# A change to a kernel

A Trainium2 kernel in raw Bass. Each change is traced through the code before it is run; then its result is given, and at the end why.

## The inputs

From the reference program:

~~~python
D_MODEL = 1024
BATCH = 1
SEQ = 1024
DEPTH = 2
CHUNK = 64
Q_BLOCK = 2 * CHUNK
N_MIXERS = 2
CONV_WIDTH = 3
MIX_WIDTH = D_MODEL
SB_HEADS = 16
SB_HEAD_DIM = MIX_WIDTH // SB_HEADS
N_MEM = 256
MEM_HEADS = 4
MEM_HEAD_DIM = 128
MEM_WIDTH = MEM_HEADS * MEM_HEAD_DIM
IN_WIDTH = 3 * MIX_WIDTH + MEM_WIDTH
OUT_WIDTH = MIX_WIDTH + MEM_WIDTH
D_FF = -(-(8 * D_MODEL) // (3 * 256)) * 256
N_CONV_LAYERS = (DEPTH + N_MIXERS - 1) // N_MIXERS
EPS = 1e-6
kernel_name = "hybrid_shortconv_stickbreaking_memxattn"
_drawn_inputs = setup_inputs
def setup_inputs(seed: int = 0) -> dict:
    key = jax.random.key(seed)
    ks = jax.random.split(key, 13)
    f32 = jnp.float32
    x = jax.random.normal(ks[0], (BATCH, SEQ, D_MODEL), f32)
    mem = jax.random.normal(ks[1], (BATCH, N_MEM, D_MODEL), f32)
    w_in = jax.random.normal(ks[2], (DEPTH, D_MODEL, IN_WIDTH), f32) * D_MODEL ** -0.5
    w_out = jax.random.normal(ks[3], (DEPTH, OUT_WIDTH, D_MODEL), f32) * OUT_WIDTH ** -0.5
    w_mem_kv = jax.random.normal(ks[4], (DEPTH, D_MODEL, 2 * MEM_WIDTH), f32) * D_MODEL ** -0.5
    w_conv = jax.random.normal(ks[5], (N_CONV_LAYERS, CONV_WIDTH, MIX_WIDTH), f32) * CONV_WIDTH ** -0.5
    w_ffn_in = jax.random.normal(ks[6], (DEPTH, D_MODEL, 2 * D_FF), f32) * D_MODEL ** -0.5
    w_ffn_out = jax.random.normal(ks[7], (DEPTH, D_FF, D_MODEL), f32) * D_FF ** -0.5
    g_mix = 1.0 + 0.02 * jax.random.normal(ks[8], (DEPTH, D_MODEL), f32)
    g_mem = 1.0 + 0.02 * jax.random.normal(ks[9], (DEPTH, D_MODEL), f32)
    g_ffn = 1.0 + 0.02 * jax.random.normal(ks[10], (DEPTH, D_MODEL), f32)
    g_q = 1.0 + 0.02 * jax.random.normal(ks[11], (DEPTH, MEM_HEAD_DIM), f32)
    g_k = 1.0 + 0.02 * jax.random.normal(ks[12], (DEPTH, MEM_HEAD_DIM), f32)
    return {"x": x, "mem": mem, "w_in": w_in, "w_out": w_out, "w_mem_kv": w_mem_kv,
            "w_conv": w_conv, "w_ffn_in": w_ffn_in, "w_ffn_out": w_ffn_out,
            "g_mix": g_mix, "g_mem": g_mem, "g_ffn": g_ffn, "g_q": g_q, "g_k": g_k}
def setup_inputs(seed=0):
    import zlib
    import numpy as np
    out = dict(_drawn_inputs(seed))
    spreads = {}
    factors = {'g_mem': 8.0, 'g_ffn': 3.366, 'g_q': 8.0, 'g_k': 8.0}
    for name, (base, spread) in spreads.items():
        noise = np.random.default_rng([zlib.crc32(name.encode()), seed]).standard_normal(out[name].shape)
        drawn = base * np.exp(spread * noise) if base else spread * noise
        out[name] = __import__('jax').numpy.asarray(drawn.astype(out[name].dtype))
    for name, factor in factors.items():
        out[name] = (out[name] * factor).astype(out[name].dtype)
    return out
~~~

## The kernel

This version passes the check below. Parts that the changes do not touch are left out, as marked.

~~~python
from contextlib import ExitStack
import numpy as np
import concourse.bass as bass
from concourse import mybir
F32 = mybir.dt.float32
F32R = mybir.dt.float32r
ALU = mybir.AluOpType
ACT = mybir.ActivationFunctionType
AX_X = mybir.AxisListType.X
P = 128
SEQ, DM, LAYERS = 1024, 1024, 2
KB = DM // P
HALF = 512
NMEM, MHEADS = 256, 4
SHEAD = 64
FF = 2816
FBLK = FF // P
FGROUPS = FBLK // 2
EPS = 1e-6
UCOLS = KB * P
WSLOTS = 3
# ... lines 22 to 29 left out
def pack_weights(w_in, w_out, w_mem_kv, w_ffn_in, w_ffn_out):
    def cols(w, c0, k0=0, kn=KB, n=P):
        return w[k0 * P:(k0 + kn) * P, c0:c0 + n].reshape(kn, P, n).transpose(1, 0, 2).reshape(P, kn * n)
    units = []
# ... lines 34 to 36 left out
    for i in range(LAYERS):
        units += [cols(w_in[i], 3 * DM + h * P) for h in range(MHEADS)]
        for b in range(KB):
            units += [cols(w_in[i], part * DM + b * P) for part in range(3)]
        for m in range(0, KB, 2):
            units += [cols(w_out[i], m * P), cols(w_out[i], (m + 1) * P),
                      cols(w_out[i], m * P, KB, MHEADS, 2 * P)]
# ... lines 44 to 54 stand in the diff
    u = f = v = 0
    for i in range(LAYERS):
        base["A", i] = (u, f, v)
        u, v = u + A_UNITS, v + A_UNITS
    for i in range(LAYERS):
        base["B", i] = (u, f, v)
# ... lines 61 to 69 left out
    with ExitStack() as ctx:
# ... lines 71 to 74 left out
        def place(name, shape, dt, offset=None):
            size = 4 * int(np.prod(shape[1:]))
            if offset is None:
                offset = cursor[0]
                cursor[0] += (size + 31) // 32 * 32
            assert offset + size <= arena_bytes, (name, offset, size, arena_bytes)
            return nc.alloc_sbuf_tensor_at(name, shape, dt, offset=arena_start + offset)
        def sem(name):
            return ctx.enter_context(nc.semaphore(name))
        x = place("x", [P, KB, SEQ], F32)
        xg_hi = place("xg_hi", [P, KB, SEQ], F32R)
        xg_lo = place("xg_lo", [P, KB, SEQ], F32R)
        raw = place("raw", [P, WSLOTS, UCOLS], F32)
        w_hi = place("w_hi", [P, WSLOTS, UCOLS], F32R)
        w_lo = place("w_lo", [P, WSLOTS, UCOLS], F32R)
# ... lines 90 to 96 left out
        taps = place("taps", [P, 3, KB], F32)
# ... lines 98 to 113 left out
        Z = cursor[0]
        K1 = 1024
        squares = [place(f"squares{i}", [P, 2, HALF], F32, Z + (36 if i == 0 else 48) * K1) for i in range(2)]
        diag = place("diag", [P, KB, P], F32, Z + 60 * K1)
        mem = place("mem", [P, KB, NMEM], F32, Z)
# ... lines 119 to 146 left out
        cy = place("cy", [P, SEQ + 2], F32, Z + 12 * K1)
        mix_f = place("mix_f", [P, KB, SEQ], F32, Z + 16 * K1 + 32)
# ... lines 149 to 159 left out
        tf = place("tf", [P, SEQ], F32, ME + 16 * K1)
        mx = place("mx", [P, KB, SEQ], F32, 64 * K1)
        me_hi = place("me_hi", [P, MHEADS, SEQ], F32R, Z)
        me_lo = place("me_lo", [P, MHEADS, SEQ], F32R, Z + 16 * K1 + 32)
        act_hi = place("act_hi", [P, 2, SEQ], F32R, Z)
# ... lines 165 to 170 stand in the diff
        d_kv = nc.dram_tensor("d_kv", (LAYERS, 4, P, MHEADS * NMEM), F32R, kind="Internal").ap()
        d_me = nc.dram_tensor("d_me", (P, MHEADS, SEQ), F32, kind="Internal").ap()
        d_mix = nc.dram_tensor("d_mix", (KB - 1, P, SEQ), F32, kind="Internal").ap()
# ... lines 174 to 180 stand in the diff
        w_hi_ready = sem("w_hi_ready")
        w_lo_ready = sem("w_lo_ready")
        w_used = sem("w_used")
        bank_full = sem("bank_full")
        evacuated = sem("evacuated")
# ... lines 186 to 235 left out
        conv_step = sem("conv_step")
# ... lines 237 to 248 left out
        o_sum_ready = sem("o_sum_ready")
# ... lines 250 to 257 left out
        mx_hi_ready = sem("mx_hi_ready")
        mx_lo_ready = sem("mx_lo_ready")
# ... lines 260 to 263 left out
        act_hi_ready = sem("act_hi_ready")
        act_lo_ready = sem("act_lo_ready")
        out_stored = sem("out_stored")
        block = ctx.enter_context(nc.Block())
        def fp(ap):
            return ap.bitcast(F32)
# ... lines 270 to 278 left out
        CHUNKS_BEFORE = [sum(j % 4 + 1 for j in range(it)) for it in range(9)]
        ITEMS, ROWS, CHUNKS = 8, 16, CHUNKS_BEFORE[8]
# ... lines 281 to 284 left out
        for it, counts in enumerate(FILL):
            for place_, n in enumerate(counts):
                for piece in range(6):
                    if steps < KB * (piece + 1) <= steps + n:
                        ENDS[it, place_] = piece
# ... lines 290 to 304 stand in the diff
                    sp.dma_start(raw[:, s, :], wpack[bass.ds(i * WSLOTS + s, 1)].rearrange("a p c -> (a p) c")
                                 ).then_inc(raw_landed[s], 16)
            v_end = base["end", LAYERS - 1][2] - 2 * KB
            for m in range(KB):
                sp.wait_ge(evacuated, v_end + 2 * m + 2)
                sp.dma_start(out[:, m, :], x[:, m, :]).then_inc(out_stored, 16)
            sp.wait_ge(out_stored, 16 * KB)
        @block.gpsimd
        def _(pool):
# ... lines 314 to 320 left out
            pool.affine_select(out=mask_f[:], in_=mask_f[:], compare_op=ALU.is_ge,
                               fill=0.0, base=0, pattern=[[1, 2 * P]], channel_multiplier=-1
                               ).then_inc(ident_steps, 1)
            pool.wait_ge(w_hi_ready, 3)
            for h in range(2):
                pool.dma_start(x[:, :, ln[h]], xT[:, :, ln[h]]).then_inc(x_in, 16)
            def add_squares(nu, m):
                for h in range(2):
# ... lines 329 to 334 left out
                    else:
                        pool.tensor_copy(R[:, ln[h]], squares[min(nu, 1)][:, h, :]).then_inc(acc_added, 1)
            for i in range(LAYERS):
# ... lines 338 to 340 left out
                pool.wait_ge(evacuated, base["A", i][2] + A_UNITS)
# ... lines 342 to 346 left out
            for i in range(LAYERS):
                if i > 0:
                    for m in range(KB):
                        add_squares(2 * i, m)
                    pool.wait_ge(evacuated, base["end", i - 1][2])
# ... lines 352 to 355 left out
                if i % 2 == 1:
# ... lines 357 to 362 left out
                    def weigh(row, par, r, t):
# ... lines 364 to 366 left out
                        pool.tensor_tensor(sig[:, par, r, 0:n - 1], sig[:, par, r, 0:n - 1],
                                           keep[:, par, r, 1:n], ALU.mult).then_inc(a_ready, 1)
                    def pair(hp, last):
                        for it in range(ITEMS):
# ... lines 371 to 373 left out
                            if not last:
                                rows = slice(it // 4 * SHEAD, (it // 4 + 1) * SHEAD)
                                toks = slice(it % 4 * 2 * P, (it % 4 + 1) * 2 * P)
                                pool.wait_ge(o_sum_ready, hp * ITEMS + (it + 1))
                                pool.dma_start(d_mix[bass.ds(hp, 1), rows, toks].rearrange("a p c -> (a p) c"),
                                               o_sum[rows, it % 2, :]).then_inc(so_stored[it % 2], 16)
                            elif it == 1:
                                for p in range(2):
                                    pool.wait_ge(so_stored[p], 16 * ITEMS // 2 * (KB - 1))
                                pool.wait_ge(w_used, base["E", i][0])
# ... lines 384 to 391 left out
        def _(act):
            def prep(u, more=0, rounds=0):
                s = u % WSLOTS
                if u >= UNITS:
                    return
                act.wait_ge(raw_landed[s], rounds * 16 + (u // WSLOTS + 1) * 16)
                if u >= WSLOTS:
                    act.wait_ge(w_used, more + (u - WSLOTS + 1))
                act.activation(w_hi[:, s, :], raw[:, s, :], ACT.Copy).then_inc(w_hi_ready, 1)
            def split(nu, m, h):
# ... lines 402 to 404 left out
                elif nu == 2:
                    act.wait_ge(evacuated, base["end", 0][2] - 2 * KB + 2 * m + h + 1)
                else:
                    act.wait_ge(evacuated, base["F", i][2])
                act.activation(xg_hi[:, m, ln[h]], x[:, m, ln[h]], ACT.Copy, scale=gain[:, g, i, m:m + 1]
                               ).then_inc(xg_hi_ready, 1)
            def square(nu, m):
                for h in range(2):
# ... lines 413 to 415 left out
                    act.activation(squares[min(nu, 1)][:, h, :], x[:, m, ln[h]], ACT.Square).then_inc(sq_ready, 1)
# ... lines 417 to 419 left out
            def norm_spread(nu):
                act.wait_ge(spread, nu + 1)
                act.activation(R[:], banks(4), ACT.Copy, scale=float(P)).then_inc(r_ready, 1)
# ... lines 423 to 434 stand in the diff
            act.wait_ge(mstat_full, 1)
            act.wait_ge(eps_made, 1)
            act.activation(mrt[:], ps[:, 4, 0:NMEM], ACT.Sqrt, bias=eps[:, 0:1]).then_inc(mroot_ready, 1)
            act.activation(mcol_t[:], ps[:, 5, 0:2], ACT.Sqrt, bias=eps[:, 0:1]).then_inc(mroot_ready, 1)
            for m in range(KB):
                act.activation(mg_hi[1][:, m, :], mem[:, m, :], ACT.Copy, scale=gain[:, 1, 1, m:m + 1]
                               ).then_inc(mg_hi_ready, 1)
            act.wait_ge(mr_ready, 2)
            def key_hi(i):
                act.wait_ge(kn_ready, i + 1)
                act.activation(ka_hi[:], kf[:], ACT.Copy).then_inc(ka_hi_ready, 1)
            for i in range(LAYERS):
                u0, f0, v0 = base["A", i]
# ... lines 448 to 456 left out
                act.wait_ge(evacuated, v0 + MHEADS)
                act.activation(ksq[:], kf[:], ACT.Square).then_inc(ksq_ready, 1)
                for g in range(2):
# ... lines 460 to 466 left out
                    act.wait_ge(w_used, u0 + MHEADS + 2 * g + 2)
                    if i > 0:
                        act.wait_ge(kv_stored, 64 * i)
                    for mb in range(2):
                        act.activation(va_hi[:, mb, g * 2 * P:(g + 1) * 2 * P], ps[:, 6 - 2 * g + mb, 0:2 * P],
                                       ACT.Copy, scale=mcol[:, mb:mb + 1]).then_inc(va_hi_ready, 1)
                act.wait_ge(kstat_full, i + 1)
                act.activation(root[:], ps[:, 6, 0:KB], ACT.Sqrt, bias=eps[:, 0:1]).then_inc(kroot_ready, 1)
            for i in range(LAYERS):
                u0, f0, v0 = base["B", i]
# ... lines 477 to 486 left out
                def query_half(h, half):
                    hd = MHEADS * i + h
                    if half == 0:
                        act.wait_ge(bank_full, f0 + h + 1)
                    else:
                        act.wait_ge(w_used, u0 + h + 1)
# ... lines 493 to 497 left out
                    act.activation(q_hi[:, h % 2, ln[half]], ps[:, b, :], ACT.Copy).then_inc(q_hi_ready, 1)
                    act.activation(qsq[:, h % 2, ln[half]], ps[:, b, :], ACT.Square).then_inc(qsq_ready, 1)
# ... lines 500 to 523 left out
                for n in range(BATCHES):
# ... lines 525 to 538 left out
                    for done in ([n - 1] if n > 0 else []) + ([n] if n == BATCHES - 1 else []):
                        act.wait_ge(mo_full, BATCHES * i + done + 1)
                        act.activation(me_f[:, done // 4, done % 4 * 2 * P:(done % 4 + 1) * 2 * P], ps[:, 2, 0:2 * P],
                                       ACT.Copy).then_inc(mo_ready, 1)
                u0, f0, v0 = base["C", i]
# ... lines 544 to 547 left out
                else:
# ... lines 549 to 554 left out
                    def project(hp, to, piece, b=7):
                        if piece in (1, 3):
                            act.wait_ge(evacuated, hp * 6 + (v0 + piece + 1))
                            dst = (sq_hi, sk_hi)[piece // 2]
                            act.activation(dst[:, to, :], tf[:], ACT.Copy).then_inc(sqk_hi_ready, 1)
                        if piece >= 6:
                            act.wait_ge(vT_full, hp * 2 + (piece - 5))
                            dst = sv[:, to, 4 * (piece - 6):4 * (piece - 5), :, 0:SHEAD]
                            act.activation(dst, ps[:, b, :].rearrange("p (b h c) -> p b h c", b=4, h=2), ACT.Copy
                                           ).then_inc(vT_hi_ready, 1)
                    def chunk(hp, it, c, first):
# ... lines 566 to 569 left out
                        act.activation(aT_hi[:, n % 2].rearrange("p a c -> p (a c)"), ps[:, 4 + n % 2, :],
                                       ACT.Copy).then_inc(aT_hi_ready, 1)
                    def pair(hp, par, last, first=False):
                        for it in range(ITEMS):
# ... lines 574 to 587 left out
                            if not (first and it == 0):
                                act.wait_ge(o_sum_ready, hp * ITEMS + it)
# ... lines 590 to 601 left out
                    pair(0, 0, False, first=True)
                    with act.Fori(0, KB // 2 - 1) as d:
                        pair(d * 2 + 1, 1, False)
                        pair(d * 2 + 2, 0, False)
                    pair(KB - 1, 1, True)
# ... lines 607 to 613 stand in the diff
                    act.wait_ge(o_sum_ready, ITEMS * KB)
# ... lines 615 to 623 stand in the diff
                for m in range(MHEADS):
                    act.activation(me_hi[:, m, :], me_f[:, m, :], ACT.Copy).then_inc(me_hi_ready, 1)
                prep(u0 + 3)
                prep(u0 + 4)
                with act.Fori(1, KB // 2) as pm:
                    for j in range(3):
                        prep(u0 + j + 2, pm * 3, pm)
                u0, f0, v0 = base["F", i]
                nu, a0 = 2 * i + 1, FBLK * i
# ... lines 633 to 636 left out
                prep(u0 + 2)
                prep(u0 + 3)
                norm_root(nu)
                norm_spread(nu)
# ... lines 641 to 656 stand in the diff
                    prep(n + 3, g * 6, g * 2)
                    silu(1, None, v + 4)
# ... lines 659 to 664 stand in the diff
                        split(nu + 1, m, h)
                    prep(base["end", i][0] + 1)
        @block.vector
        def _(dve):
            def prep(u, more=0, rounds=0):
                s = u % WSLOTS
                if u >= UNITS:
                    return
                dve.wait_ge(w_hi_ready, more + (u + 1))
                dve.tensor_tensor(w_lo[:, s, :], raw[:, s, :], fp(w_hi[:, s, :]), ALU.subtract
                                  ).then_inc(w_lo_ready, 1)
            def split(nu, m, h):
                i, g = nu // 2, 2 * (nu % 2)
                dve.wait_ge(xg_hi_ready, split_count(nu, m, h))
                dve.scalar_tensor_tensor(xg_lo[:, m, ln[h]], x[:, m, ln[h]], gain[:, g, i, m:m + 1],
                                         fp(xg_hi[:, m, ln[h]]), ALU.mult, ALU.subtract).then_inc(xg_lo_ready, 1)
# ... lines 681 to 686 left out
            def diagonal(dst, signal):
                dve.tensor_tensor(dst[:], ident[:].unsqueeze(1).to_broadcast([P, KB, P]),
                                  recip[:].unsqueeze(2).to_broadcast([P, KB, P]), ALU.mult).then_inc(signal, 1)
# ... lines 690 to 692 left out
            def scaled(dst, b, h):
                dve.tensor_tensor(dst, ps[:, b, :], R[:, ln[h]], ALU.mult).then_inc(evacuated, 1)
            dve.memset(eps[:], EPS).then_inc(eps_made, 1)
            dve.wait_ge(consts_in, 48)
            def memory_lo(i):
                for m in range(KB):
# ... lines 699 to 706 stand in the diff
            prep(2)
            dve.wait_ge(mroot_ready, 2)
            dve.reciprocal(mr[:], mrt[:]).then_inc(mr_ready, 1)
            dve.reciprocal(mcol[:], mcol_t[:]).then_inc(mr_ready, 1)
# ... lines 711 to 713 left out
            def normed_keys(i):
                dve.wait_ge(kspread, i + 1)
                dve.wait_ge(evacuated, base["A", i][2] + MHEADS)
# ... lines 717 to 721 left out
                dve.tensor_tensor(ka_lo[:], kf[:], fp(ka_hi[:]), ALU.subtract).then_inc(ka_lo_ready, 1)
                dve.wait_ge(ka_lo_ready, i + 1)
            for i in range(LAYERS):
                u0, f0, v0 = base["A", i]
                def keys_out(n):
                    dve.wait_ge(w_used, u0 + n + 1)
                    dve.tensor_tensor(kf[:, n * NMEM:(n + 1) * NMEM], ps[:, n, 0:NMEM], mr[:], ALU.mult
                                      ).then_inc(evacuated, 1)
# ... lines 730 to 741 left out
                for g in range(2):
# ... lines 743 to 747 left out
                    for mb in range(2):
                        dve.wait_ge(va_hi_ready, MHEADS * i + 2 * g + mb + 1)
                        cols = slice(g * 2 * P, (g + 1) * 2 * P)
                        dve.scalar_tensor_tensor(
                            va_lo[:, mb, cols], ps[:, 6 - 2 * g + mb, 0:2 * P], mcol[:, mb:mb + 1],
                            fp(va_hi[:, mb, cols]), ALU.mult, ALU.subtract).then_inc(evacuated, 1)
                reciprocals((kroot_ready, i + 1), i + 1)
                diagonal(kdiag, kdiag_ready)
            for i in range(LAYERS):
                u0, f0, v0 = base["B", i]
# ... lines 758 to 761 left out
                def query_half(h, half):
                    hd = MHEADS * i + h
                    dve.wait_ge(qsq_ready, 2 * hd + half + 1)
                    dve.tensor_tensor(q_lo[:, h % 2, ln[half]], ps[:, (6 if h == 1 else 0) + half, :],
                                      fp(q_hi[:, h % 2, ln[half]]), ALU.subtract).then_inc(evacuated, 1)
                def query_root(h):
# ... lines 768 to 776 left out
                    dve.tensor_tensor(rq_t[:], rq_v[:], y, ALU.mult).then_inc(rq_step, 1)
                    dve.wait_ge(rq_step, s0 + 2)
                    dve.tensor_tensor(rq_t[:], rq_t[:], y, ALU.mult).then_inc(rq_step, 1)
                    dve.wait_ge(rq_step, s0 + 3)
                    dve.tensor_scalar(rq_t[:], rq_t[:], -0.5, 1.5, ALU.mult, ALU.add).then_inc(rq_step, 1)
                    dve.wait_ge(rq_step, s0 + 4)
                    dve.tensor_tensor(y, y, rq_t[:], ALU.mult).then_inc(rq_ready, 1)
                    dve.wait_ge(rq_ready, hd + 1)
                def maxima(n):
# ... lines 786 to 795 left out
                    dve.scalar_tensor_tensor(nbias[:, b, :], smax[:, b, :], -1.0, rq[:, h % 2, tb:tb + 2],
                                             ALU.mult, ALU.mult).then_inc(nbias_ready, 1)
                def normalize(n):
# ... lines 799 to 804 left out
                    dve.tensor_tensor(prob[:, b], prob[:, b], rsums[:, b, :].unsqueeze(2).to_broadcast([P, 2, NMEM]),
                                      ALU.mult).then_inc(prob_ready, 1)
# ... lines 807 to 810 left out
                dve.tensor_scalar(eps_r2[:], ps[:, 5, 0:KB], EPS, EPS, ALU.add, ALU.mult).then_inc(eps_r2_ready, 1)
# ... lines 812 to 819 left out
                for n in range(BATCHES):
# ... lines 821 to 832 left out
                    dve.tensor_tensor(pT_lo[:, b].rearrange("p a c -> p (a c)"), ps[:, 6 + b, :],
                                      fp(pT_hi[:, b].rearrange("p a c -> p (a c)")), ALU.subtract
                                      ).then_inc(pT_lo_ready, 1)
                u0, f0, v0 = base["C", i]
# ... lines 837 to 843 stand in the diff
                            for h in range(2):
                                if h == 0:
                                    dve.wait_ge(bank_full, b * 3 + (f0 + j + 1))
# ... lines 847 to 864 stand in the diff
                        dve.wait_ge(keep_ready, row + 1)
                        k = keep[:, par, r, 0:n][:, ::-1]
                        dve.tensor_tensor_scan(k, k, k, 1.0, ALU.mult, ALU.bypass).then_inc(scanned, 1)
                    def project(hp, piece, b=7):
                        part, h = piece // 2, piece % 2
                        if h == 0:
                            dve.wait_ge(bank_full, hp * 3 + (f0 + part + 1))
                            if part > 0:
                                dve.wait_ge(sqk_lo_ready, hp * 2 + part)
                        else:
                            dve.wait_ge(w_used, hp * 3 + (u0 + part + 1))
                        if part == 0:
                            dve.scalar_tensor_tensor(tf[:, ln[h]], ps[:, b, :], float(SHEAD) ** -0.5,
                                                     R[:, ln[h]], ALU.mult, ALU.mult).then_inc(evacuated, 1)
                        else:
                            scaled(tf[:, ln[h]], b, h)
                    def lo_part(hp, to, part):
                        hi, lo = ((sq_hi, sq_lo), (sk_hi, sk_lo))[part]
# ... lines 883 to 885 left out
                    def values(hp, to, n, b=7):
                        blocks = slice(4 * n, 4 * n + 4)
# ... lines 888 to 897 left out
                    def pair(hp, par, last, first=False):
                        for it in range(ITEMS):
# ... lines 900 to 919 left out
                            if last:
                                dst = mx[rows, KB - 1, t * 2 * P:(t + 1) * 2 * P]
                            else:
                                dst = o_sum[rows, it % 2, :]
                                if not (first and it < 2):
                                    dve.wait_ge(so_stored[it % 2], hp * (8 * ITEMS) + 16 * (it // 2))
                            dve.wait_ge(o_low_ready, hp * ITEMS + (it + 1))
                            dve.tensor_tensor(dst, ps[0:SHEAD, 6, 0:2 * P], o_low[rows, :], ALU.add
                                              ).then_inc(o_sum_ready, 1)
# ... lines 929 to 940 left out
                    pair(0, 0, False, first=True)
                    with dve.Fori(0, KB // 2 - 1) as d:
                        pair(d * 2 + 1, 1, False)
                        pair(d * 2 + 2, 0, False)
# ... lines 945 to 955 stand in the diff
                    dve.wait_ge(me_hi_ready, MHEADS * i + m + 1)
                    dve.tensor_tensor(me_lo[:, m, :], me_f[:, m, :], fp(me_hi[:, m, :]), ALU.subtract
                                      ).then_inc(me_lo_ready, 1)
# ... lines 959 to 962 left out
                def add_pair(pm, block):
                    for j in range(4):
                        if j < 3:
                            dve.wait_ge(bank_full, pm * 3 + (f0 + j + 1))
                        else:
                            dve.wait_ge(w_used, pm * 3 + (u0 + 3))
                        xs = block(j // 2)[:, ln[j % 2]]
                        dve.tensor_tensor(xs, xs, ps[:, j, :], ALU.add).then_inc(evacuated, 1)
# ... lines 971 to 975 left out
                u0, f0, v0 = base["F", i]
                nu, a0 = 2 * i + 1, FBLK * i
                for m, h in split_order(nu):
                    split(nu, m, h)
                for m in range(KB):
                    for h in range(2):
# ... lines 982 to 987 left out
                        else:
                            dve.wait_ge(evacuated, v0)
                            dve.tensor_copy(R[:, ln[h]], squares[1][:, h, :]).then_inc(acc_added, 1)
# ... lines 991 to 994 left out
                def fill(dst, blk, f, u, b0):
                    for h in range(2):
                        if h == 0:
                            dve.wait_ge(bank_full, f)
# ... lines 999 to 1011 stand in the diff
                    for n in range(2 * KB):
                        m, h = n // 2, n % 2
                        if n < 2 * KB - 1:
                            dve.wait_ge(bank_full, f + (n + 1))
                        else:
                            dve.wait_ge(w_used, u)
                        dve.tensor_tensor(x[:, m, ln[h]], x[:, m, ln[h]], ps[:, (j0 + n) % 8, :], ALU.add
                                          ).then_inc(evacuated, 1)
                        if after and h == 1 and m > 0:
                            after(m - 1)
                    if after:
                        after(KB - 1)
                fill(gate, 0, f0 + 1, u0 + 1, 0)
                fill(gate, 1, f0 + 2, u0 + 2, 2)
                prep(u0 + 4)
                fill(up, 0, f0 + 3, u0 + 3, 6)
                prep(u0 + 5)
# ... lines 1029 to 1035 stand in the diff
                    prep(n + 2, more)
                    fill(gate, 0, f + 1, more + (n + 1), 2)
                    prep(n + 3, more)
                    fill(gate, 1, f + 2, more + (n + 2), 4)
                    prep(n + 4, more)
                    down(f + 2, more + (n + 4), v + 4, 6)
                    prep(n + 5, more)
                    prep(n + 6, more)
                    fill(up, 0, f + 18, more + (n + 5), 22)
                    prep(n + 7, more)
# ... lines 1046 to 1051 stand in the diff
                    down(fe - 15, ue, ve - 16, 2, after=lambda m: [split(nu + 1, m, h) for h in range(2)])
                    prep(ue + 1)
                else:
                    down(fe - 15, ue, ve - 16, 2)
        @block.tensor
        def _(pe):
            def three(out, whi, wlo, mhi, mlo, start, stop):
                pe.matmul(out, whi, mhi, start=start, stop=False)
                pe.matmul(out, whi, mlo, start=False, stop=False)
                return pe.matmul(out, wlo, mhi, start=False, stop=stop)
            def unit(u, more, bank_of, waits, first=None, halves=(0, 1)):
                s = u % WSLOTS
                pe.wait_ge(w_lo_ready, more + (u + 1))
                for h in halves:
                    if waits[h] is not None:
                        pe.wait_ge(evacuated, waits[h])
                    for k in range(KB):
                        if first is not None:
                            pe.wait_ge(xg_lo_ready, split_count(first, k, h))
                        c = slice(k * P, (k + 1) * P)
                        last = three(ps[:, bank_of(h), :], w_hi[:, s, c], w_lo[:, s, c],
                                     xg_hi[:, k, ln[h]], xg_lo[:, k, ln[h]], k == 0, k == KB - 1)
                    last.then_inc(bank_full if h == 0 else w_used, 1)
# ... lines 1075 to 1084 left out
            def memory_keys(i, n):
                u = base["A", i][0] + n
                s = u % WSLOTS
                pe.wait_ge(w_lo_ready, u + 1)
# ... lines 1089 to 1094 left out
                last.then_inc(w_used, 1)
# ... lines 1096 to 1105 left out
            for i in range(LAYERS):
                u0, f0, v0 = base["A", i]
                if i > 0:
                    pe.wait_ge(evacuated, v0)
# ... lines 1110 to 1118 left out
                for g in range(2):
                    for n in range(2):
                        u = u0 + MHEADS + 2 * g + n
                        s = u % WSLOTS
                        pe.wait_ge(w_lo_ready, u + 1)
# ... lines 1124 to 1137 left out
            for i in range(LAYERS):
                u0, f0, v0 = base["B", i]
# ... lines 1140 to 1148 left out
                def scores(n):
# ... lines 1150 to 1156 left out
                    ks = slice(h * NMEM, (h + 1) * NMEM)
# ... lines 1158 to 1239 left out
                u0, f0, v0 = base["C", i]
# ... lines 1241 to 1249 left out
                else:
# ... lines 1251 to 1281 left out
                    def turn_values(hp, n, b0=7):
                        pe.wait_ge(evacuated, hp * 6 + (v0 + 6))
# ... lines 1284 to 1301 left out
                    def weighted(hp, it, c, par, first):
                        n, t = CHUNKS_BEFORE[it] + c, it % 4
                        pe.wait_ge(aT_lo_ready, hp * CHUNKS + (n + 1))
                        if c == 0 and not (first and it == 0):
                            pe.wait_ge(o_sum_ready, hp * ITEMS + it)
# ... lines 1307 to 1312 left out
                    def pair(hp, par, last, first=False):
                        steps = [0]
                        def fill(n):
                            while n > 0 and not last:
                                piece, k = divmod(steps[0], KB)
                                k1 = min(k + n, KB)
                                project(hp + 1, piece, range(k, k1))
                                steps[0] += k1 - k
                                n -= k1 - k
# ... lines 1322 to 1351 left out
                    pair(0, 0, False, first=True)
                    with pe.Fori(0, KB // 2 - 1) as d:
                        pair(d * 2 + 1, 1, False)
                        pair(d * 2 + 2, 0, False)
                    pair(KB - 1, 1, True)
# ... lines 1357 to 1375 stand in the diff
                        pe.wait_ge(me_lo_ready, MHEADS * (i + 1))
                    for a in range(2):
                        for h in range(2):
                            for k in range(MHEADS):
                                c = slice((2 * k + a) * P, (2 * k + a + 1) * P)
                                last = three(ps[:, 2 * a + h, :], w_hi[:, s, c], w_lo[:, s, c],
                                             me_hi[:, k, ln[h]], me_lo[:, k, ln[h]], False, k == MHEADS - 1)
                            last.then_inc(w_used if a == 1 and h == 1 else bank_full, 1)
                out_pair(0, True)
                with pe.Fori(1, KB // 2) as pm:
# ... lines 1386 to 1392 stand in the diff
                    for q in range(2 * KB):
                        m, h = q // 2, q % 2
                        pe.wait_ge(evacuated, v + (q - 5))
# ... lines 1396 to 1402 stand in the diff
                            last.then_inc(w_used, 2)
                unit(u0, 0, lambda h: h, (None, None), first=2 * i + 1)
                unit(u0 + 1, 0, lambda h: 2 + h, (None, None))
                unit(u0 + 2, 0, lambda h: 6 + h, (None, None))
                norm(2 * i + 1)
# ... lines 1408 to 1422 stand in the diff
    def blocks(v):
        v = np.asarray(v)
        return np.ascontiguousarray(np.moveaxis(v.reshape(*v.shape[:-1], KB, P), -1, 0))
    weights = [np.asarray(w) for w in (w_in, w_out, w_mem_kv, w_ffn_in, w_ffn_out)]
    arrays = {
        "xT": np.ascontiguousarray(np.asarray(x)[0].reshape(SEQ, KB, P).transpose(2, 1, 0)),
        "memT": np.ascontiguousarray(np.asarray(mem)[0].reshape(NMEM, KB, P).transpose(2, 1, 0)),
# ... lines 1430 to 1441 left out
~~~

## The check

Each version is built for the chip and then run in the instruction-level simulator with its race detector on. The run must end, and the outputs must be finite and agree with the reference within bounds. A version can fail by a data race, a semaphore race, a deadlock, NaN or inf, wrong values, a read of memory that it has not written, or a refusal by the build. The simulator fills memory that was never written with NaN and refuses most reads of bytes that still belong to an earlier tile.

## Change 1, to the kernel above

~~~diff
--- before.py
+++ after.py
@@ -44,11 +44,10 @@
         def gate_up(g, part):
             return [cols(w_ffn_in[i], part * FF + (2 * g + j) * P) for j in range(2)]
         units += gate_up(0, 0) + gate_up(0, 1)
-        for g in range(1, FGROUPS):
-            units += gate_up(g, 0)
-            units += [w_ffn_out[i, (2 * (g - 1) + j) * P:(2 * (g - 1) + j + 1) * P] for j in range(2)]
-            units += gate_up(g, 1)
-        units += [w_ffn_out[i, (FBLK - 2 + j) * P:(FBLK - 1 + j) * P] for j in range(2)]
+        down = [[w_ffn_out[i, (2 * g + j) * P:(2 * g + j + 1) * P] for j in range(2)] for g in range(FGROUPS)]
+        for g in range(1, FGROUPS - 1):
+            units += gate_up(g, 0) + down[g - 1] + gate_up(g, 1)
+        units += gate_up(FGROUPS - 1, 0) + gate_up(FGROUPS - 1, 1) + down[-2] + down[-1]
     return np.ascontiguousarray(np.stack(units))
 def trunk(nc, xT, memT, wpack, vectors, out):
     base = {}
@@ -165,6 +164,8 @@
         act_lo = place("act_lo", [P, 2, SEQ], F32R, Z + 8 * K1)
         gate = place("gate", [P, 2, SEQ], F32, Z + 16 * K1)
         up = place("up", [P, 2, SEQ], F32, Z + 24 * K1)
+        act_hi2 = place("act_hi2", [P, 2, SEQ], F32R, Z + 32 * K1)
+        act_lo2 = place("act_lo2", [P, 2, SEQ], F32R, Z + 40 * K1)
         ps = ctx.enter_context(nc.psum_tensor("ps", [P, 8, HALF], F32))
         def banks(b, n=2):
             return ps[:, b:b + n, :].rearrange("p a c -> p (a c)")
@@ -174,7 +175,7 @@
         d_x = nc.dram_tensor("d_x", (P, KB, SEQ), F32, kind="Internal").ap()
         consts_in = sem("consts_in")
         x_in = sem("x_in")
-        mem_in = sem("mem_in")
+        mem_in = [sem(f"mem_in{h}") for h in range(2)]
         consts_made = sem("consts_made")
         ident_steps = sem("ident_steps")
         raw_landed = [sem(f"raw_landed{s}") for s in range(WSLOTS)]
@@ -290,15 +291,18 @@
                 steps += n
         assert len(ENDS) == 6
         ln = slice(0, HALF), slice(HALF, SEQ)
+        mix_order = [(m, h) for h in range(2) for m in range(KB - 1)] + [(KB - 1, h) for h in range(2)]
         BATCHES = 4 * MHEADS
         @block.sync
         def _(sp):
-            sp.dma_start(mem[:], memT).then_inc(mem_in, 16)
             for name, src in vectors:
                 dst = {"gain": gain, "taps": taps, "g_heads": g_heads}[name]
                 sp.dma_start(dst[:], src).then_inc(consts_in, 16)
             for s in range(WSLOTS):
                 sp.dma_start(raw[:, s, :], wpack[s]).then_inc(raw_landed[s], 16)
+                if s == 0:
+                    for h in range(2):
+                        sp.dma_start(mem[:, 4 * h:4 * h + 4, :], memT[:, 4 * h:4 * h + 4, :]).then_inc(mem_in[h], 16)
             with sp.Fori(1, UNITS // WSLOTS) as i:
                 for s in range(WSLOTS):
                     sp.wait_ge(w_lo_ready, i * WSLOTS + (s + 1 - WSLOTS))
@@ -423,12 +427,13 @@
             act.wait_ge(ident_steps, 4)
             act.activation(ident_r[:], ident[:], ACT.Copy).then_inc(consts_made, 1)
             act.activation(mask_r[:], mask_f[:], ACT.Copy).then_inc(consts_made, 1)
-            act.wait_ge(mem_in, 16)
+            prep(0)
             act.wait_ge(consts_in, 48)
             for m in range(KB):
+                if m % 4 == 0:
+                    act.wait_ge(mem_in[m // 4], 16)
                 act.activation(mg_hi[0][:, m, :], mem[:, m, :], ACT.Copy, scale=gain[:, 1, 0, m:m + 1]
                                ).then_inc(mg_hi_ready, 1)
-            prep(0)
             prep(1)
             act.activation(msq[:], mem[:], ACT.Square).then_inc(msq_ready, 1)
             prep(2)
@@ -607,7 +612,7 @@
                 u0, f0, v0 = base["E", i]
                 if i % 2 == 0:
                     source = mix_f
-                    act.wait_ge(conv_step, 5 * KB + 1)
+                    act.wait_ge(conv_step, 5 * (KB - 1) + 1)
                     act.wait_ge(w_used, u0)
                 else:
                     source = mx
@@ -615,9 +620,13 @@
                     act.dma_start(me_f[:], d_me).then_inc(me_loaded, 16)
                     act.dma_start(x[:], d_x).then_inc(x_back, 16)
                     act.wait_ge(mx_loaded, 16)
-                for h in range(2):
-                    for m in range(KB):
-                        act.activation(xg_hi[:, m, ln[h]], source[:, m, ln[h]], ACT.Copy).then_inc(mx_hi_ready, 1)
+                for m, h in mix_order:
+                    if m == KB - 1:
+                        if i % 2 == 0:
+                            act.wait_ge(conv_step, 5 * KB + 1)
+                        else:
+                            act.wait_ge(o_sum_ready, ITEMS * KB)
+                    act.activation(xg_hi[:, m, ln[h]], source[:, m, ln[h]], ACT.Copy).then_inc(mx_hi_ready, 1)
                 prep(u0 + 2)
                 if i % 2 == 1:
                     act.wait_ge(me_loaded, 16)
@@ -641,16 +650,16 @@
                 def silu(blk, blocks, visits):
                     act.wait_ge(evacuated, visits)
                     act.activation(gate[:, blk, :], gate[:, blk, :], ACT.Silu).then_inc(silu_done, 1)
-                def products(blocks):
+                def products(blocks, dst=act_hi):
                     for blk in range(2):
                         act.wait_ge(prod_ready, blocks + (blk + 1))
-                        act.activation(act_hi[:, blk, :], up[:, blk, :], ACT.Copy).then_inc(act_hi_ready, 1)
+                        act.activation(dst[:, blk, :], up[:, blk, :], ACT.Copy).then_inc(act_hi_ready, 1)
                 silu(0, a0, v0 + 2)
                 silu(1, a0, v0 + 4)
                 prep(u0 + 4)
                 prep(u0 + 5)
                 products(a0)
-                with act.Fori(0, FGROUPS - 1) as g:
+                with act.Fori(0, FGROUPS - 2) as g:
                     n, v = u0 + 4, g * 24 + (v0 + 8)
                     prep(n + 2, g * 6, g * 2)
                     silu(0, None, v + 2)
@@ -659,6 +668,16 @@
                     for j in (4, 5, 6, 7):
                         prep(n + j, g * 6, g * 2)
                     products(g * 2 + (a0 + 2))
+                n, v = u0 + 4 + 6 * (FGROUPS - 2), v0 + 8 + 24 * (FGROUPS - 2)
+                prep(n + 2)
+                silu(0, None, v + 2)
+                prep(n + 3)
+                silu(1, None, v + 4)
+                prep(n + 4)
+                prep(n + 5)
+                products(a0 + FBLK - 2, act_hi2)
+                prep(n + 6)
+                prep(n + 7)
                 prep(base["end", i][0])
                 if i + 1 < LAYERS:
                     for m, h in split_order(nu + 1):
@@ -699,8 +718,8 @@
                     dve.wait_ge(mg_hi_ready, KB * i + m + 1)
                     dve.scalar_tensor_tensor(mg_lo[i][:, m, :], mem[:, m, :], gain[:, 1, i, m:m + 1],
                                              fp(mg_hi[i][:, m, :]), ALU.mult, ALU.subtract).then_inc(mg_lo_ready, 1)
+            prep(0)
             memory_lo(0)
-            prep(0)
             prep(1)
             dve.scalar_tensor_tensor(g_qk[:], g_heads[:, 0, :], float(P) ** 0.5, g_heads[:, 1, :],
                                      ALU.mult, ALU.mult).then_inc(gqk_ready, 1)
@@ -837,7 +856,7 @@
                 dve.wait_ge(r_ready, 2 * i + 1)
                 if i % 2 == 0:
                     dve.memset(cy[:, 0:2], 0.0).then_inc(conv_step, 1)
-                    with dve.Fori(0, KB) as b:
+                    def block_out(b):
                         dve.wait_ge(conv_step, b * 5 + 1)
                         for j, dst in enumerate((cb, cc, cu)):
                             prep(u0 + j + 2, b * 3)
@@ -847,18 +866,22 @@
                                 else:
                                     dve.wait_ge(w_used, b * 3 + (u0 + j + 1))
                                 scaled(dst[:, ln[h]], 2 * j + h, h)
+                    def convolve(b, at):
                         dve.wait_ge(evacuated, b * 6 + (v0 + 6))
                         dve.tensor_tensor(cy[:, 2:], cu[:], cc[:], ALU.mult).then_inc(conv_step, 1)
                         dve.wait_ge(conv_step, b * 5 + 2)
-                        mixed = mix_f[:, bass.ds(b, 1), :].rearrange("p a c -> p (a c)")
-                        dve.tensor_scalar(mixed, cy[:, 2:], taps[:, 2, bass.ds(b, 1)], None, ALU.mult
-                                          ).then_inc(conv_step, 1)
+                        mixed = mix_f[:, at, :].rearrange("p a c -> p (a c)")
+                        dve.tensor_scalar(mixed, cy[:, 2:], taps[:, 2, at], None, ALU.mult).then_inc(conv_step, 1)
                         for j in (1, 0):
                             dve.wait_ge(conv_step, b * 5 + (4 - j))
-                            dve.scalar_tensor_tensor(mixed, cy[:, j:j + SEQ], taps[:, j, bass.ds(b, 1)], mixed,
+                            dve.scalar_tensor_tensor(mixed, cy[:, j:j + SEQ], taps[:, j, at], mixed,
                                                      ALU.mult, ALU.add).then_inc(conv_step, 1)
                         dve.wait_ge(conv_step, b * 5 + 5)
                         dve.tensor_tensor(mixed, mixed, cb[:], ALU.mult).then_inc(conv_step, 1)
+                    with dve.Fori(0, KB - 1) as b:
+                        block_out(b)
+                        convolve(b, bass.ds(b, 1))
+                    block_out(KB - 1)
                 else:
                     def scan(row, par, r, t):
                         n = 2 * P * (t + 1)
@@ -945,11 +968,12 @@
                     pair(KB - 1, 1, True)
                 u0, f0, v0 = base["E", i]
                 source = mix_f if i % 2 == 0 else mx
-                for h in range(2):
-                    for m in range(KB):
-                        dve.wait_ge(mx_hi_ready, 2 * KB * i + KB * h + m + 1)
-                        dve.tensor_tensor(xg_lo[:, m, ln[h]], source[:, m, ln[h]], fp(xg_hi[:, m, ln[h]]), ALU.subtract
-                                          ).then_inc(mx_lo_ready, 1)
+                for n, (m, h) in enumerate(mix_order):
+                    if i % 2 == 0 and n == 2 * (KB - 1):
+                        convolve(KB - 1, slice(KB - 1, KB))
+                    dve.wait_ge(mx_hi_ready, 2 * KB * i + n + 1)
+                    dve.tensor_tensor(xg_lo[:, m, ln[h]], source[:, m, ln[h]], fp(xg_hi[:, m, ln[h]]), ALU.subtract
+                                      ).then_inc(mx_lo_ready, 1)
                 prep(u0 + 2)
                 dve.wait_ge(mx_lo_ready, 2 * KB * (i + 1))
                 for m in range(MHEADS):
@@ -999,13 +1023,13 @@
                         else:
                             dve.wait_ge(w_used, u)
                         scaled(dst[:, blk, ln[h]], (b0 + h) % 8, h)
-                def product(blk, blocks, visits):
+                def product(blk, blocks, visits, hi=act_hi, lo=act_lo):
                     dve.wait_ge(evacuated, visits)
                     dve.wait_ge(silu_done, blocks + (blk + 1))
                     dve.tensor_tensor(up[:, blk, :], gate[:, blk, :], up[:, blk, :], ALU.mult
                                       ).then_inc(prod_ready, 1)
                     dve.wait_ge(act_hi_ready, blocks + (blk + 1))
-                    dve.tensor_tensor(act_lo[:, blk, :], up[:, blk, :], fp(act_hi[:, blk, :]), ALU.subtract
+                    dve.tensor_tensor(lo[:, blk, :], up[:, blk, :], fp(hi[:, blk, :]), ALU.subtract
                                       ).then_inc(act_lo_ready, 1)
                 def down(f, u, v, j0, after=None):
                     dve.wait_ge(evacuated, v)
@@ -1029,7 +1053,7 @@
                 fill(up, 1, f0 + 4, u0 + 4, 0)
                 product(0, a0, v0 + 6)
                 product(1, a0, v0 + 8)
-                with dve.Fori(0, FGROUPS - 1) as g:
+                with dve.Fori(0, FGROUPS - 2) as g:
                     n, f, v, b = u0 + 4, g * 19 + (f0 + 4), g * 24 + (v0 + 8), g * 2 + (a0 + 2)
                     more = g * 6
                     dve.wait_ge(act_lo_ready, b)
@@ -1046,6 +1070,22 @@
                     fill(up, 1, f + 19, more + (n + 6), 24)
                     product(0, b, v + 22)
                     product(1, b, v + 24)
+                n, f, v, b = (u0 + 4 + 6 * (FGROUPS - 2), f0 + 4 + 19 * (FGROUPS - 2), v0 + 8 + 24 * (FGROUPS - 2),
+                              a0 + FBLK - 2)
+                dve.wait_ge(act_lo_ready, b)
+                prep(n + 2)
+                fill(gate, 0, f + 1, n + 1, 2)
+                prep(n + 3)
+                fill(gate, 1, f + 2, n + 2, 4)
+                prep(n + 4)
+                fill(up, 0, f + 3, n + 3, 6)
+                prep(n + 5)
+                fill(up, 1, f + 4, n + 4, 8)
+                product(0, b, v + 6, act_hi2, act_lo2)
+                product(1, b, v + 8, act_hi2, act_lo2)
+                down(f + 4, n + 6, v + 8, 2)
+                prep(n + 6)
+                prep(n + 7)
                 ue, fe, ve = base["end", i]
                 prep(ue)
                 if i + 1 < LAYERS:
@@ -1357,19 +1397,22 @@
                 u0, f0, v0 = base["E", i]
                 pe.wait_ge(evacuated, v0)
                 def out_pair(pm, first):
-                    for a in range(2):
-                        s = (u0 + a) % WSLOTS
-                        pe.wait_ge(w_lo_ready, pm * 3 + (u0 + a + 1))
-                        for h in range(2):
-                            if not first:
-                                pe.wait_ge(evacuated, pm * 4 + (v0 + 2 * a + h - 3))
-                            for k in range(KB):
-                                if first and a == 0:
-                                    pe.wait_ge(mx_lo_ready, 2 * KB * i + KB * h + k + 1)
-                                c = slice(k * P, (k + 1) * P)
-                                last = three(ps[:, 2 * a + h, :], w_hi[:, s, c], w_lo[:, s, c],
-                                             xg_hi[:, k, ln[h]], xg_lo[:, k, ln[h]], k == 0, False)
-                        last.then_inc(w_used, 1)
+                    for ks in (range(KB - 1), range(KB - 1, KB)) if first else (range(KB),):
+                        for a in range(2):
+                            s = (u0 + a) % WSLOTS
+                            if 0 in ks:
+                                pe.wait_ge(w_lo_ready, pm * 3 + (u0 + a + 1))
+                            for h in range(2):
+                                if not first:
+                                    pe.wait_ge(evacuated, pm * 4 + (v0 + 2 * a + h - 3))
+                                for k in ks:
+                                    if first and a == 0:
+                                        pe.wait_ge(mx_lo_ready, 2 * KB * i + mix_order.index((k, h)) + 1)
+                                    c = slice(k * P, (k + 1) * P)
+                                    last = three(ps[:, 2 * a + h, :], w_hi[:, s, c], w_lo[:, s, c],
+                                                 xg_hi[:, k, ln[h]], xg_lo[:, k, ln[h]], k == 0, False)
+                            if KB - 1 in ks:
+                                last.then_inc(w_used, 1)
                     s = (u0 + 2) % WSLOTS
                     pe.wait_ge(w_lo_ready, pm * 3 + (u0 + 3))
                     if first:
@@ -1386,7 +1429,7 @@
                     out_pair(pm, False)
                 u0, f0, v0 = base["F", i]
                 pe.wait_ge(evacuated, v0)
-                def down(n, more, blocks, v, j0):
+                def down(n, more, blocks, v, j0, hi=act_hi, lo=act_lo):
                     for j in range(2):
                         pe.wait_ge(w_lo_ready, more + (n + j + 1))
                     pe.wait_ge(act_lo_ready, blocks)
@@ -1396,7 +1439,7 @@
                         for j in range(2):
                             s, c = (n + j) % WSLOTS, slice(m * P, (m + 1) * P)
                             last = three(ps[:, (j0 + q) % 8, :], w_hi[:, s, c], w_lo[:, s, c],
-                                         act_hi[:, j, ln[h]], act_lo[:, j, ln[h]], j == 0, j == 1)
+                                         hi[:, j, ln[h]], lo[:, j, ln[h]], j == 0, j == 1)
                         if q < 2 * KB - 1:
                             last.then_inc(bank_full, 1)
                         else:
@@ -1408,15 +1451,18 @@
                 pe.wait_ge(diag_ready, 2 * i + 2)
                 spread_factors(diag, 4, spread)
                 unit(u0 + 3, 0, lambda h: h, (v0 + 1, v0 + 2))
-                with pe.Fori(0, FGROUPS - 1) as g:
+                with pe.Fori(0, FGROUPS - 2) as g:
                     n, more, v = u0 + 4, g * 6, g * 24 + (v0 + 8)
                     unit(n, more, lambda h: 2 + h, (v - 5, v - 4))
                     unit(n + 1, more, lambda h: 4 + h, (v - 3, v - 2))
                     down(n + 2, more, g * 2 + (FBLK * i + 2), v + 4, 6)
                     unit(n + 4, more, lambda h: (22 + h) % 8, (v + 15, v + 16))
                     unit(n + 5, more, lambda h: (24 + h) % 8, (v + 17, v + 18))
-                ue, fe, ve = base["end", i]
-                down(ue - 2, 0, FBLK * (i + 1), ve - 16, 2)
+                n, v = u0 + 4 + 6 * (FGROUPS - 2), v0 + 8 + 24 * (FGROUPS - 2)
+                for j in range(4):
+                    unit(n + j, 0, lambda h: (2 + 2 * j + h) % 8, (v + 2 * j - 5, v + 2 * j - 4))
+                down(n + 4, 0, FBLK * (i + 1) - 2, v + 8, 2)
+                down(n + 6, 0, FBLK * (i + 1), v + 24, 2, act_hi2, act_lo2)
 def kernel(x, mem, w_in, w_out, w_mem_kv, w_conv, w_ffn_in, w_ffn_out, g_mix, g_mem, g_ffn, g_q, g_k):
     import concourse.bacc as bacc
     from concourse.bass_utils import run_bass_kernel_spmd
~~~

### Trace

1. The hunks in order.
 - `pack_weights`: the last FFN group is packed as gate, up, then `down[-2] + down[-1]`.
 - Placement: `act_hi2` at Z+32K, `act_lo2` at Z+40K, 8 KiB each.
 - `mem_in` becomes two semaphores, and `mix_order` is added.
 - SP: `mem` is loaded in two halves after `raw` slot 0.
 - ACT start: `prep(0)` is moved up and the `mem_in` waits are split.
 - ACT E: the conv wait is lowered to `5 * (KB - 1) + 1`, and the copies follow `mix_order`.
 - ACT F: `products` takes `dst`, the loop is one trip shorter, and a tail is added.
 - DVE start: `prep(0)` goes before `memory_lo(0)`.
 - DVE C, layer 0: the loop body is split into `block_out` and `convolve`. Seven trips run, then `block_out(KB - 1)`.
 - DVE E: `convolve(KB - 1, slice(KB - 1, KB))` is called inside the `mix_order` loop.
 - DVE F: `product` takes `hi, lo`, and a tail is added.
 - PE E: `out_pair(0, True)` runs k 0..6 for both `a`, then k 7.
 - PE F: `down` takes operands, and a tail is added.

2. Start. ACT runs `prep(0)`, which waits `raw_landed[0]` ≥ 16, then `consts_in` ≥ 48. At m=0 it waits `mem_in[0]` ≥ 16 and at m=4 `mem_in[1]` ≥ 16. Each half has its own semaphore and one DMA, so 16 means that half has landed; the Trainium skill's DMA page says only the full 16 shows this. DVE reads `mem` after `mg_hi_ready`, and `prep(0)` on DVE waits `w_hi_ready` ≥ 1, which ACT now gives first. SP needs no answer for its initial loads. This part closes.

3. Unit order. With FGROUPS = 11, the old stream has 4 + 10·6 + 2 = 66 units. The new one has 4 + 9·6 + 4 + 4 = 66. The loop g = 0..8 covers units u0+4..u0+57, and the tail base is u0+58. Gate and up are n..n+3, `down` uses n+4, n+5, then n+6, n+7 = u0+64, u0+65. These match the packing.

4. The new FFN buffers. `act_hi2` is Z+32K..40K and `act_lo2` is Z+40K..48K. `squares[0]` at Z+36K serves `nu` = 0 only. `squares[1]` starts at Z+48K, and `diag` starts at Z+60K. `up` ends at Z+32K. `mix_f` ends at Z+48K+32 and belongs to the earlier E stage. No overlap with `squares[1]` or `diag` shows.

5. The tail counts. Gate and up evacuate v+1..v+8, and `product(1, b, v + 8, ...)` agrees. PE `down(n + 4, ..., v + 8, 2)` waits v+8+(q−5), and DVE's first down evacuates v+9..v+24. The second waits from v+19 on and starts again at bank 2. Sixteen visits from bank 2 end at bank 1, so the next starts at 2. These close.

6. The conv layer, i = 0, on DVE. The memset makes `conv_step` 1. Trip b=0: `block_out(0)` waits 1. `convolve` waits `evacuated` ≥ 0·6 + (v0+6), then makes five increments to 6. Trip b=3 begins at 16 and ends at 21. Trip b=6 begins at 31 and ends at 36. `block_out(7)` waits 7·5+1 = 36, which is met, and evacuates six halves. After it, 48 conv halves are evacuated. Its preps reach u0+23, u0+24 and u0+25, that is, the last conv unit and two E units. Nothing stops here.

7. ACT in E, i = 0. It waits `conv_step` ≥ 36 and `w_used` ≥ E's `u0`. Does overwriting `xg_hi` race with PE's conv matmuls? `w_used` at E's `u0` means that all earlier units have been used, so it does not. ACT then copies 14 halves (m 0..6, h 0 and 1), and `mx_hi_ready` reaches 14. At m=7 it waits `conv_step` ≥ 41.

8. DVE in E, i = 0. n = 0..13 wait `mx_hi_ready` 1..14 and write 14 halves of `xg_lo`. At n = 14 it calls `convolve(KB - 1, slice(KB - 1, KB))`. Its first line is
 `dve.wait_ge(evacuated, b * 6 + (v0 + 6))`.
 Which `v0` does this read? `convolve` is a nested `def` with parameters `b, at` only. `v0` is a variable of the enclosing `_(dve)`. That same function has since executed `u0, f0, v0 = base["E", i]`, printed just above `source = mix_f if i % 2 == 0 else mx`. Python looks the closed-over name up when the call runs, so `v0` is E's value, not C's.

9. The number. With C's base c, the intended wait is c + 42 + 6 = c + 48, already true. The emitted wait is e + 48, where e is `base["E", 0][2]`. What is the count then? The lines that set e in `base` are left out, but the uses fix it. PE opens E with `pe.wait_ge(evacuated, v0)`, and `out_pair` with pm=1, a=0, h=0 waits 4 + v0 − 3 = v0+1, the first evacuation of pair 0. So e is the count on entering E, and the wait asks for 48 more.

10. Who could supply those 48? The printed increments of `evacuated` are on DVE: `scaled`, `query_half`, `add_pair`, `down` and the key and value evacuations. E itself yields only 4 pairs × 4 = 16, all in `add_pair`, after this point in DVE's program. The Trainium skill's PSUM page describes the VectorE queue as strict FIFO, so later DVE work cannot pass the wait. Could another engine help first? PE's first pass issues k 0..6 on 14 ready halves, then for k=7 waits `mx_lo_ready` ≥ `mix_order.index((7, 0)) + 1` = 15. DVE has given 14.

11. ACT's side of the circle: at m=7 it waits `conv_step` ≥ 41. Only the body of `convolve(7)` moves it from 36 to 41, behind the stalled wait. Pool and SP depend on later evacuations and `w_lo_ready`. DVE waits for its own future evacuations, ACT for DVE and PE for DVE. No schedule avoids this.

12. Does `block_out` have the same fault? Its calls all come before the reassignment, so its `u0, f0` are C's. The other half of `convolve` uses `conv_step` with `b` only: 37, 38, 39, 40 are right. Only the `evacuated` term goes wrong.

13. Layer 1's E. ACT's second `o_sum_ready` wait repeats the printed one before the loads, and `convolve` is not called. This is harmless, and not reached.

14. Weighing. The start-up reordering, the buffers and the tail counts hold on the printed lines. The late-bound `v0` makes DVE wait for e+48 when the count is e, in layer 0, before any new FFN access. It is certain on every schedule, so the forecast is that the run stops with the engines waiting.

Verdict before the run: it deadlocks (chance of passing: 3 in 100).

### Result

The version deadlocked.

~~~text
DeadlockException: Deadlock detected!
simulate(): machine quiescent with 41 timeline(s) still parked — deadlock:
  core 0 I-12282: parked on SemWait { wait: SyncWait { sync_type: semaphore, id: 110, ant_name: Some("w_lo_ready"), wait_mode: sem_ge_reg, wait_value: None, wait_reg: Some("SP_tmp_161") }, receive_overhead_ns: 0 }
  core 0 I-277: parked on SemWait { wait: SyncWait { sync_type: semaphore, id: 116, ant_name: Some("sq_ready"), wait_mode: sem_ge_imm, wait_value: Some(33), wait_reg: None }, receive_overhead_ns: 35 }
  core 0 I-3145: parked on SemWait { wait: SyncWait { sync_type: semaphore, id: 113, ant_name: Some("evacuated"), wait_mode: sem_ge_imm, wait_value: Some(120), wait_reg: None }, receive_overhead_ns: 7 }
[cut]
~~~

## Trying a fix

Steps 8 to 11 found it. I-3145's `evacuated` ≥ 120 is likely step 9's e + 48 with e = 72; the intended c + 48 is likely 72. Parked `sq_ready` and `w_lo_ready` waits follow. The message is cut. `convolve` must keep C's `v0`.

~~~diff
--- before.py
+++ after.py
@@ -867,5 +867,5 @@
                                     dve.wait_ge(w_used, b * 3 + (u0 + j + 1))
                                 scaled(dst[:, ln[h]], 2 * j + h, h)
-                    def convolve(b, at):
+                    def convolve(b, at, v0=v0):
                         dve.wait_ge(evacuated, b * 6 + (v0 + 6))
                         dve.tensor_tensor(cy[:, 2:], cu[:], cc[:], ALU.mult).then_inc(conv_step, 1)
~~~

The default is evaluated at the `def`, so all eight calls wait on C's count, and the last asks for visits already made. `conv_step` then reaches 41 and the circle opens. No count or byte changes. The remaining risk lies in code not yet reached: the split `out_pair` from k=7 on, and the FFN tail with `act_hi2` and `act_lo2`, whose bytes left-out tiles of layer 1 may share. Their printed counts agree, so a pass is likely. Chance of passing: 87 in 100.

The patched version passed the check.

The run confirms that with C's `v0` bound in the signature of `convolve` the call in E's stage goes through, and that the rest of the change passes along with it; the patched version was not run on a chip. Python calls `convolve` twice, not eight times: once inside `dve.Fori`, whose body runs seven trips, and once in E; both now take C's count. No increment and no byte changes, but one count does: the threshold of the last wait falls from e + 48 to c + 48. The patch cures the fault, adds no ordering and gives up no part of the change. Saving C's count under its own name when C begins, and reading that name in `convolve`, would also serve; this was not run. The forecast's doubt about layer 1's tiles rested on left-out lines.

## Why change 1 failed

Python looks up a name that a nested function closes over when the call runs, whereas a default argument is evaluated once, at the `def`; the rule comes from the code's language. Before the change the wait stood inline in the conv loop, ahead of E's reassignment of `v0`, so it could read only C's count. On a chip the same unsatisfiable wait would hang, a cause that the Trainium skill's page on debugging hangs lists; not run.

The trace in hindsight. The trace's forecast was right. Step 8 decided it by asking which `v0` the delayed call reads, and steps 9 to 11 closed the circle through DVE, ACT and PE. Step 9 could not read E's base from the printed lines and used only relations; the message now fits a base of 72. The start-up order, the second activation buffers and the FFN tail of steps 2 to 5 stand unchanged in the patched version, which passed in the simulator. Step 10's list of the printed increments leaves out the one that `project` makes itself; it is also on DVE, in layer 1, so the conclusion stands. Step 13 called layer 1's E stage harmless, and the pass agrees.

To carry over. When a nested function may be called after a name that it closes over, such as `v0`, has been reassigned, check which value that name holds at each call. Then check that the resulting threshold counts the work the wait is meant for, and that increments which do not themselves depend on that wait can reach it.
